# A change to a kernel

A Trainium2 kernel in raw Bass. Each change is traced through the code before it is run; then its result is given, and at the end why.

## The inputs

From the reference program:

~~~python
D_MODEL = 1024
BATCH = 1
SEQ = 256
DEPTH = 1
CTX_LEN = 256
GRID_W = 64
N_MIXERS = 2
EPS = 1e-6
N_MOD = 6
HG_EXPAND = 128
HG_HEADS = D_MODEL // HG_EXPAND
HG_DV = D_MODEL // HG_HEADS
HG_CHUNK = 64
N_HG_PROJ = 5
POOL_WINDOWS = (2, 4, 8, 16)
POOL_GROUPS = len(POOL_WINDOWS)
POOL_GDIM = D_MODEL // POOL_GROUPS
N_EXPERTS = 16
N_EXPERT_GROUPS = 4
EXPERTS_PER_GROUP = N_EXPERTS // N_EXPERT_GROUPS
TOP_K = 2
D_EXPERT = 256
DEPTH_2 = 4
CHUNK = 64
N_MIXERS_2 = 3
N_RET = (DEPTH_2 + 2) // 3
N_CONV = (DEPTH_2 + 1) // 3
N_SB = DEPTH_2 // 3
RET_HEADS = 4
RET_DK = D_MODEL // RET_HEADS
RET_DV = 2 * D_MODEL // RET_HEADS
ROPE_BASE = 10000.0
CONV_WIDTH = 31
SB_HEADS = 16
SB_DH = D_MODEL // SB_HEADS
SB_BLOCK = 128
D_FF = 4 * D_MODEL
_drawn_inputs = setup_inputs
def setup_inputs(seed=0):
    out = dict(first_inputs(seed))
    for name, value in second_inputs(seed + 1).items():
        if name != "x":
            out[name + "_2"] = value
    return out
def setup_inputs(seed=0):
    import zlib
    import numpy as np
    out = dict(_drawn_inputs(seed))
    spreads = {}
    factors = {'ctx': 3.501,
     'c_ctx': 4.236,
     'hg_lb_fwd': 2.786,
     'hg_lb_bwd': 2.729,
     'ret_q_norm_2': 3.88,
     'ret_k_norm_2': 3.925,
     'ret_gn_w_2': 4.004,
     'ret_gn_b_2': 7.964,
     'conv_pw1_b_2': 8.0,
     'conv_dw_b_2': 5.817,
     'conv_ln_w_2': 5.491,
     'conv_ln_b_2': 8.0,
     'conv_pw2_b_2': 7.091,
     'sb_q_norm_2': 8.0,
     'sb_k_norm_2': 26.847,
     'final_norm_2': 8.208}
    for name, (base, spread) in spreads.items():
        noise = np.random.default_rng([zlib.crc32(name.encode()), seed]).standard_normal(out[name].shape)
        drawn = base * np.exp(spread * noise) if base else spread * noise
        out[name] = __import__('jax').numpy.asarray(drawn.astype(out[name].dtype))
    for name, factor in factors.items():
        out[name] = (out[name] * factor).astype(out[name].dtype)
    return out
~~~

## The kernel

This version passes the check below. Parts that the changes do not touch are left out, as marked.

~~~python
from contextlib import ExitStack
import concourse.bass as bass
from concourse import mybir
F32 = mybir.dt.float32
F32R = mybir.dt.float32r
I32 = mybir.dt.int32
ALU = mybir.AluOpType
ACT = mybir.ActivationFunctionType
AX = mybir.AxisListType.X
MUL, ADD, SUB = ALU.mult, ALU.add, ALU.subtract
D = 1024
EPS = 1e-6
NEG = -1e30
NR, NS = 3, 4
# ... lines 15 to 30 left out
class Signal:
    def __init__(self, name, sem, table, counted):
        self.name, self.sem, self.table, self.n, self.counted = name, sem, table, 0, counted
# ... lines 34 to 37 left out
    def also(self, *event):
        if event:
            self.table[event] = self.n
    def at(self, *event):
        return self.sem, self.table[event] if self.counted else 1
    def last(self):
        return self.sem, self.n
class Landed:
    def __init__(self, sem):
        self.sem, self.n = sem, 0
    def __call__(self):
        self.n += 16
        return self.sem, 16
    def all(self, n):
        return self.sem, 16 * n
class Banks:
    def __init__(self, signals, place, freed):
        self.signals, self.place, self.freed = signals, place, freed
        self.turn, self.now = {}, {}
    def hold(self, pe, bank, *use):
        for name, value in self.freed.get(self.now.get(bank), ()):
            pe.wait_ge(self.signals[name].sem, value)
        self.now[bank] = use
        self.place[use] = bank
        return bank
    def next(self, pe, group, *use):
        k = self.turn.get(group, 0)
        self.turn[group] = k + 1
        return self.hold(pe, group[k % len(group)], *use)
    def of(self, *use):
        return self.place.get(use, 0)
    def free(self, use, *signals):
# ... lines 70 to 76 stand in the diff
    def plan(w, k0, nk, n0, nn):
        items.append((w[128 * k0:128 * (k0 + nk), n0:n0 + nn].rearrange("(k p) n -> p k n", p=128), nk, nn))
    def cols(w, n0, count):
        for j in range(count):
            plan(w, 0, 8, n0 + 256 * j, 256)
# ... lines 82 to 99 stand in the diff
        plan(wi, 4, 4, 1024 + 512 * c, 512)
    gate(0)
    gate(1)
# ... lines 103 to 151 left out
    for j in range(4):
        cols(I["sb_w_in_2"][0], 256 * j, 1)
        cols(I["sb_w_in_2"][0], 1024 + 256 * j, 1)
    rows(I["sb_w_out_2"][0], 8)
# ... lines 156 to 162 stand in the diff
        sb = lambda n, s, d=F32: ctx.enter_context(nc.sbuf_tensor(n, s, d))
        values = table.setdefault("values", {})
        signals = {}
        def signal(name):
            signals[name] = Signal(name, sem(name), values.setdefault(name, {}), "counted" in table)
            return signals[name]
        prj, trn, mm = signal("pe_project"), signal("pe_transpose"), signal("pe_product")
        whi_, ahi, aps, act = signal("act_weight_hi"), signal("act_hi"), signal("act_evacuate"), signal("act_other")
        wlv, vlo, vps, xr, vec = (signal("dve_weight_lo"), signal("dve_lo"), signal("dve_evacuate"),
                                  signal("dve_residual"), signal("dve_other"))
# ... lines 173 to 179 stand in the diff
        s_out = sem("out_landed")
        banks = Banks(signals, table.setdefault("place", {}), table.setdefault("freed", {}))
        bank = [ctx.enter_context(nc.psum_tensor(f"bank{i}", [128, 512], F32)) for i in range(8)]
        X = [sb(f"X{i}", [128, D])[:, :] for i in range(2)]
        raw = [sb(f"raw{i}", [128, 2048]) for i in range(NR)]
        whi = [sb(f"whi{i}", [128, 2048], F32R) for i in range(NS)]
        wlo = [sb(f"wlo{i}", [128, 2048], F32R) for i in range(NS)]
        HH, HL = sb("HH", [128, 4096], F32R), sb("HL", [128, 4096], F32R)
        YH, YL = sb("YH", [128, 2048], F32R), sb("YL", [128, 2048], F32R)
        CST = sb("CST", [128, C_END])
# ... lines 190 to 193 left out
        RBC = sb("RBC", [128, 256])
        MR = sb("MR", [4, 512])
        GI = sb("GI", [1, 8], I32)
        G1B, G2B = sb("G1B", [128, D]), sb("G2B", [128, D])
        ar = lambda o, n: ARENA[:, o:o + n]
        ident, ones, blk = CST[:, 0:128], CST[:, 128:256], CST[:, 256:384]
        f32 = lambda ap: ap.bitcast(F32)
# ... lines 201 to 209 stand in the diff
                turns = [NR, NR + 1] + turns
            if i == base["ret", 0]:
                turns = [t for t in turns if t < NR]
            turns.append(turns.pop(0))
            place.append(turns[-1])
# ... lines 215 to 228 stand in the diff
            r = 0
# ... lines 230 to 236 stand in the diff
        H8 = [eight(h[:, 0:2048]) for h in (HH, HL)]
        H16 = [eight(h[:, :]) for h in (HH, HL)]
        HX, HC = [h[:, :, 0:256] for h in H16], [h[:, :, 256:512] for h in H16]
        Y8 = [eight(h[:, :]) for h in (YH, YL)]
        eps = SM[:, 0:1]
# ... lines 242 to 255 stand in the diff
        rbc2 = twice(RBC[:, :])
        LB, LB1 = SM[:, 18:34], SM[:, 34:50]
        QO = eight(ar(0, 2048))
# ... lines 259 to 264 left out
        SC = [ar(12800 + 512 * i, 512) for i in range(2)]
        kd2 = two(ar(13824, 512))
# ... lines 267 to 272 stand in the diff
        HRS = SM[:, 50:54]
        PL = [ar(640 * i, 640) for i in range(2)]
# ... lines 275 to 355 left out
        def sync_program(sp):
            state, moe = {}, base["moe"]
            def load(i):
                if i >= len(items):
                    return
                src, nk, nn = items[i]
                if i == moe + 47:
                    sp.wait_ge(*vec.at("chosen"))
                    state["group"] = sp.value_load(GI[0:1, 0:1], min_val=0, max_val=3)
# ... lines 365 to 371 stand in the diff
            def load_mod(n):
                c, half = 4 + n // 2, n % 2
                if n >= 12:
# ... lines 375 to 386 stand in the diff
                src = I["w_mod"][0][512 * half:512 * half + 512, 512 * c:512 * c + 512]
                sp.dma_start(w.rearrange("p (k n) -> p k n", k=4), src.rearrange("(k p) n -> p k n", p=128)).then_inc(
# ... lines 389 to 413 stand in the diff
                    for n in range(12, 16):
                        load_mod(n)
                if i == moe + 15:
                    sp.wait_ge(*mm.at("mod_late", 11, 1))
                    sp.dma_start(FG, I["final_g"].rearrange("(o n) -> o n", o=1).to_broadcast([128, 1024])).then_inc(
                        *fgl())
                if i == moe + NR + 2:
                    sp.wait_ge(*xr.at("x", "hg", 0))
                    sp.dma_start(RW, I["router_w"].rearrange("(k p) e -> p k e", p=128)).then_inc(*router())
                    sp.dma_start(RB, I["router_b"].rearrange("(o e) -> o e", o=1).to_broadcast([128, 16])).then_inc(
                        *router())
                    sp.dma_start(G2B[:, :], bm[0:1, 5120:6144].to_broadcast([128, 1024])).then_inc(*gateb())
                    sp.dma_start(ar(8576, 776), I["consts"][:, C_MOE:C_MOE + 776]).then_inc(*router())
                for r in range(2):
                    if i == base["ret", r] + NR + 2:
                        quiet(BEFORE["ret", r])
                        sp.dma_start(ar(8192, 2048), I["consts"][:, C_RET:C_RET + 2048]).then_inc(*retc[r]())
                if i == base["conv"] + NR + 2:
                    quiet(BEFORE["conv"])
                    sp.dma_start(BO, I["conv_pw2_b_2"].to_broadcast([128, 1024])).then_inc(*convc())
                if i == base["sb"] + NR + 2:
                    quiet(BEFORE["sb"])
                    sp.dma_start(MSK, I["consts"][:, C_SB:C_SB + 384]).then_inc(*sbc())
                load(i)
            quiet(("ffn", 3))
            sp.dma_start(FN, I["final_norm_2"].rearrange("(o n) -> o n", o=1).to_broadcast([128, 1024])).then_inc(*finl())
            for i in range(2):
                sp.wait_ge(*vec.at("final", i))
                sp.dma_start(out[0, 128 * i:128 * i + 128, :], XN[i]).then_inc(s_out, 16)
            sp.wait_ge(s_out, 32)
        def tensor_program(pe):
            state = {"next": 0, "late": 0}
            def take():
# ... lines 447 to 457 stand in the diff
                return pe.matmul(ps, ll, rh, start=False, stop=stop)
            def proj_b(use, acts=None, n=256, ready=None, group=RING):
                a = acts or H8
                bs = [banks.next(pe, group, "b", use, m) for m in range(n // 256)]
                i, w = take()
                for k in range(8):
                    if ready is not None and k % 2 == 0:
                        pe.wait_ge(*(vlo, plo)[k // 2 % 2].at("n", ready, k // 2))
# ... lines 466 to 473 left out
                x.then_inc(*prj("item", i))
                prj.also("b", use)
            def proj_a(stage, acts, k0, begin, end):
# ... lines 477 to 489 left out
                x.then_inc(*prj("item", i))
# ... lines 491 to 494 left out
            def columns(k):
                src, n, off = pt[k]
                b = banks.next(pe, RING, "columns", k)
                pe.transpose(bank[b][:, 0:n], src[0:n, :], ident[0:n, 0:n]).then_inc(*trn("columns", k))
            def rms_rows(stage):
                banks.hold(pe, 0, "rms", stage)
                pe.wait_ge(*vec.at("rstd", stage))
                for i in range(2):
# ... lines 503 to 514 stand in the diff
                            x = pe.transpose(bank[b][:, 256 * m + 128 * i:256 * m + 128 * i + 128],
                                             xs[i][:, 128 * k:128 * k + 128], ident)
# ... lines 517 to 538 stand in the diff
                b = banks.next(pe, RING, "mod_cols", c)
                pe.wait_ge(*pmod.at("sums", c))
                if c // 2 in slot:
                    for k in range(4):
                        x = pe.matmul(bank[b][:, k:k + 1], acc[:, 128 * k:128 * k + 128], ones[:, 0:1], start=True, stop=True)
                else:
                    x = pe.matmul(bank[b][:, :], ones, acc, start=True, stop=True)
                x.then_inc(*trn("mod_cols", c))
            def unit_scores(u):
# ... lines 548 to 557 left out
                for h in range(2):
# ... lines 559 to 562 left out
                    x.then_inc(*trn("kdt", u, h))
# ... lines 564 to 613 left out
            def spread(p, b):
                banks.hold(pe, b, "hg_spread", p)
                pe.wait_ge(*vec.at("hg_scales", p))
                for h in range(2):
                    for t in range(2):
                        n = 2 * h + t
                        x = pe.matmul(bank[b][:, 128 * n:128 * n + 128], HRS[:, n:n + 1].to_broadcast([128, 128]), ident,
                                      start=True, stop=True)
                x.then_inc(*mm("hg_spread", p))
            def hgrn():
# ... lines 624 to 648 stand in the diff
                        for m in range(4):
                            if half == 0:
                                banks.hold(pe, m, "v", c, m)
                            for k in range(4):
                                q = 4 * half + k
                                cc = slice(128 * m, 128 * m + 128)
# ... lines 655 to 666 stand in the diff
                    p = READ_OUT.get(u)
                    unit_scores(u)
# ... lines 669 to 678 left out
                for j in range(4):
                    pe.wait_ge(*vlo.at("hg_y", j))
# ... lines 681 to 1052 left out
            ffn(2)
            ret(1)
            ffn(3)
# ... lines 1056 to 1078 stand in the diff
            def rstd(stage):
                ac.wait_ge(*vec.at("mean2", stage))
                ac.activation(ST[:, 12:14], ST[:, 10:12], ACT.Sqrt, bias=eps, scale=1.0 / D).then_inc(*act("rms", stage))
            def norm(stage, dst, shifted=False, late=False, ft=FT):
                if not late:
                    rstd(stage)
                for q in range(4):
                    ac.wait_ge(*(vec if shifted else vps).at("ft", stage, q))
                    ac.copy(dst[0][:, 2 * q:2 * q + 2, :], ft[:, 2 * q:2 * q + 2, :]).then_inc(*ahi("n", stage, q))
# ... lines 1088 to 1092 left out
            def unit_gate(u):
                p, d = u // 2, u % 2
                ac.wait_ge(*prj.at("b", ("z", u)))
                if u:
                    ac.wait_ge(*trn.at("kdt", u - 1, 1))
# ... lines 1098 to 1110 left out
            def unit_vec(u):
                d = u % 2
                last = 63 if d == 0 else 0
# ... lines 1114 to 1124 left out
            def products(n):
                ac.wait_ge(s_mod[n % 4], 16 * (n // 4 + 1))
                w = MRAW[n % 4].rearrange("p (k n) -> p k n", k=4)
                for k in range(4):
                    x = 4 * (n % 2) + k
                    ac.mul(w[:, k, :], w[:, k, :], cs[:, x, 0:1]).then_inc(*act("products", n))
            def hgrn():
                for k in range(1, 5):
                    load_rows(ac, k, rows)
                ac.wait_ge(*vps.at("columns", 0))
# ... lines 1135 to 1157 stand in the diff
                for j in range(4):
                    take()
                    ac.wait_ge(*prj.at("b", ("q", j)))
# ... lines 1161 to 1176 stand in the diff
                        banks.free(("v", c, m), aps)
                take()
# ... lines 1179 to 1181 left out
                def squares(p):
                    ac.wait_ge(*vps.at("hg_out", p))
                    ac.activation(HSQ, QO[:, 2 * p:2 * p + 2, :], ACT.Square).then_inc(*act("hg_sq", p))
# ... lines 1185 to 1192 left out
                def high(p):
                    s = slice(2 * p, 2 * p + 2)
                    ac.wait_ge(*vec.at("hg_y", p))
                    ac.copy(Y8[0][:, s, :], QO[:, s, :]).then_inc(*ahi("hg_y", p))
                for u in range(8):
                    p = READ_OUT.get(u)
                    ac.wait_ge(*trn.at("kdt", u, 0))
                    b = banks.of("kdt", u, 0)
                    ac.copy(KDT[:, 0, :, :], bank[b][:, :]).then_inc(*aps("kdt", u))
# ... lines 1202 to 1224 left out
            def moe():
                def mod_rows(c):
                    ac.wait_ge(*mm.at("mod_late", c, 1))
                    ac.copy((MR[:, :], G1B[0:4, 0:512])[c - 10], bank[(0, 2)[c - 10]][0:4, :]).then_inc(
                        *act("mod_rows", c))
                    banks.free(("mod_rows", c), act)
                def modulated(b, piece):
                    bk = banks.of("gather", b, piece)
                    ac.wait_ge(*mm.at("gather", b, piece))
                    if b:
                        ac.wait_ge(*vlo.at("h", b - 1, piece))
                    for k in range(4 * piece, 4 * piece + 4):
                        o = 128 * (k % 4)
                        ac.activation(FTB[:, 128 * k:128 * k + 128], bank[bk][:, o:o + 128], ACT.Identity,
                                      scale=MS[:, 16 + k:17 + k], bias=sh2[:, k:k + 1]).then_inc(*act("ftb", b, piece))
                    banks.free(("gather", b, piece), act)
# ... lines 1241 to 1251 left out
                def square(q):
# ... lines 1253 to 1258 left out
                    ac.copy(FT[:, 2 * q:2 * q + 2, :], bank[b][:, :]).then_inc(*aps("ft", "moe", q))
# ... lines 1260 to 1348 left out
                    ac.activation(SQ2[h8 % 2], bank[b][:, :], ACT.Square).then_inc(*aps("square", st, h8))
# ... lines 1350 to 1461 left out
                    ac.activation(SQ3[n % 2], bank[b][:, :], ACT.Square).then_inc(*aps("square", "sb", n))
# ... lines 1463 to 1522 left out
            ffn(3)
            rstd("final")
# ... lines 1525 to 1542 stand in the diff
            def columns(k):
                _, n, off = pt[k]
                b = banks.of("columns", k)
                ve.wait_ge(*trn.at("columns", k))
                ve.tensor_copy(PRM[:, off:off + n], bank[b][:, 0:n]).then_inc(*vps("columns", k))
                banks.free(("columns", k), vps)
            def rstd(stage, before, at=0):
                ve.wait_ge(*act.at("x2", before, at + 3))
                p = ST[:, at:at + 4].rearrange("p (i h) -> p i h", h=2)
                ve.tensor_tensor(ST[:, 10:12], p[:, :, 0], p[:, :, 1], ADD).then_inc(*vec("mean2", stage))
                ve.wait_ge(*act.at("rms", stage))
                ve.reciprocal(ST[:, 8:10], ST[:, 12:14]).then_inc(*vec("rstd", stage))
            def rms_rows(stage, before, at=0):
                rstd(stage, before, at)
                ve.wait_ge(*mm.at("rms", stage))
                ve.tensor_copy(RBC[:, :], bank[0][:, 0:256]).then_inc(*vps("rms", stage))
                banks.free(("rms", stage), vps)
                ve.wait_ge(*vps.last())
            def norm(stage, scale, shift, dst, before, at=0, late=False, ft_free=None):
                if not late:
                    rms_rows(stage, before, at)
                if ft_free == "moe":
                    ve.wait_ge(*ahi.at("h", 4, 1))
                elif ft_free is not None:
                    ve.wait_ge(*plo.at("n", ft_free, 3))
                def low_part(q):
                    kk = slice(2 * q, 2 * q + 2)
                    ve.wait_ge(*ahi.at("n", stage, q))
                    ve.tensor_tensor(dst[1][:, kk, :], FT[:, kk, :], f32(dst[0][:, kk, :]), SUB).then_inc(
                        *vlo("n", stage, q))
                for q in range(4):
                    b = banks.of("norm", stage, q)
                    ve.wait_ge(*trn.at("norm", stage, q))
                    for m in range(2):
                        k = 2 * q + m
                        src, sc = bank[b][:, 256 * m:256 * m + 256], scale[:, k:k + 1]
# ... lines 1579 to 1583 left out
                            x.then_inc(*vps("ft", stage, q))
# ... lines 1585 to 1612 left out
            def mod_cols(c):
                which, half = c // 2, c % 2
# ... lines 1615 to 1620 left out
                    ve.tensor_copy(TM, bank[b][:, 0:16]).then_inc(*vps("mod_cols", c))
# ... lines 1622 to 1627 left out
                    ve.tensor_tensor(o[:, :, 0], bank[b][:, 0:4], bb[:, :, 0], ADD).then_inc(*vps("mod_cols", c))
# ... lines 1629 to 1632 left out
                    ve.tensor_tensor(g, g, bank[b][:, :], ADD).then_inc(*vps("mod_cols", c))
                    banks.free(("mod_cols", c), vps)
            def unit_vec(u):
# ... lines 1636 to 1652 left out
                ref, last = (31, 63) if d == 0 else (32, 0)
# ... lines 1654 to 1672 left out
            def unit_scores(u):
# ... lines 1674 to 1682 left out
                ve.wait_ge(*trn.at("kdt", u, 1))
                ve.tensor_copy(KDT[:, 1, :, :], bank[b][:, :]).then_inc(*vps("kdt", u))
                banks.free(("kdt", u, 1), vps)
            def unit_state(u):
# ... lines 1687 to 1689 left out
                ve.wait_ge(*mm.at("state", u))
# ... lines 1691 to 1694 left out
                for n, c in enumerate(order):
                    for h in range(2):
                        b, o = (bs[2], 256 * h + 128 * (n // 2)) if c % 2 else (bs[h], 128 * (n + 1))
                        ve.wait_ge(vec.sem, vec.n - 1)
                        ve.scalar_tensor_tensor(SA[:, h, n + 1, :], SA[:, h, n, :],
                                                DEC[:, 8 * d + 4 * h + c:8 * d + 4 * h + c + 1], bank[b][:, o:o + 128],
                                                MUL, ADD).then_inc(*vec("state", u))
                for n in range(3):
                    banks.free(("state", u, n), vec)
            def hgrn():
                columns(0)
                ve.wait_ge(*act.at("cs"))
# ... lines 1707 to 1713 stand in the diff
                        ve.tensor_tensor(ft[:, 2 * q:2 * q + 2, :], two(bank[b][:, :]), rbc2, MUL).then_inc(
                            *vps("hat", stage, q))
# ... lines 1716 to 1721 stand in the diff
                def low_part(v, q):
                    stage, ft, dst = (("hg_x", FT, HX), ("hg_c", FTC, HC))[v]
                    kk = slice(2 * q, 2 * q + 2)
# ... lines 1725 to 1752 stand in the diff
                    mx, e0, e1 = SM[:, 50:58], SM[:, 58:66], SM[:, 66:74]
# ... lines 1754 to 1772 stand in the diff
                        ve.tensor_copy(VT[:, m, 512 * c:512 * c + 512], bank[m][:, :]).then_inc(*vps("v", c, m))
# ... lines 1774 to 1780 stand in the diff
                unit_vec(0)
                take()
                def mean(p):
                    b = banks.of("hg_sums", p)
# ... lines 1785 to 1787 left out
                def gated(p):
                    y = QO[:, 2 * p:2 * p + 2, :]
                    ve.wait_ge(*aps.at("g", p))
                    ve.scalar_tensor_tensor(y, y, prm("hg_gnorm", 0), two(HSG), MUL, MUL).then_inc(*vec("hg_gated", p))
# ... lines 1792 to 1794 left out
                def scaled(p):
# ... lines 1796 to 1800 left out
                    ve.wait_ge(*ahi.at("hg_y", p))
                    ve.tensor_tensor(Y8[1][:, y, :], QO[:, y, :], f32(Y8[0][:, y, :]), SUB).then_inc(*vlo("hg_y", p))
# ... lines 1803 to 1860 left out
                    ve.tensor_copy(FT[:, 2 * q:2 * q + 2, :], two(bank[b][:, :])).then_inc(*vps("ft", "moe", q))
# ... lines 1862 to 1934 left out
                ve.tensor_copy(CW[:, 0:4], bank[3][:, 0:4]).then_inc(*vps("weights"))
# ... lines 1936 to 1965 left out
                        ve.tensor_copy(CW[:, 4:20], bank[3][:, 260:276]).then_inc(*vps("weights"))
# ... lines 1967 to 2253 left out
            ve.wait_ge(*vec.last())
            ve.wait_ge(*finl.all(1))
            for i in range(2):
                ve.scalar_tensor_tensor(XN[i], X[i][:, :], ST[:, 8 + i:9 + i], FN, MUL, MUL).then_inc(*vec("final", i))
        def pool_program(po):
            def norm(stage, dst, ft=FT):
                for q in (1, 3):
                    kk = slice(2 * q, 2 * q + 2)
                    po.wait_ge(*ahi.at("n", stage, q))
                    po.tensor_tensor(dst[1][:, kk, :], ft[:, kk, :], f32(dst[0][:, kk, :]), SUB).then_inc(
                        *plo("n", stage, q))
            def own(ins):
                ins.then_inc(*pmod())
                po.wait_ge(*pmod.last())
            def row_sums(c):
                acc = MACC[c % 2]
                tiles = [MRAW[(2 * c - 8 + half) % 4] for half in range(2)]
                po.wait_ge(*act.at("products", 2 * c - 7))
# ... lines 2272 to 2274 left out
                if c >= 6:
                    po.wait_ge(*trn.at("mod_cols", c - 2))
                own(po.tensor_tensor(acc, tiles[0][:, 0:512], tiles[0][:, 512:1024], ADD))
# ... lines 2278 to 2284 stand in the diff
                norm(stage, H8)
        sync_program(nc.sync)
# ... lines 2287 to 2348 left out
~~~

## The check

Each version is built for the chip and then run in the instruction-level simulator with its race detector on. The run must end, and the outputs must be finite and agree with the reference within bounds. A version can fail by a data race, a semaphore race, a deadlock, NaN or inf, wrong values, a read of memory that it has not written, or a refusal by the build. The simulator fills memory that was never written with NaN and refuses most reads of bytes that still belong to an earlier tile. The race detector takes semaphore waits and drains, with what follows from them, as order. Queue order serves between TensorE's matmuls and transposes, except in the row-tile case below; on another engine it does not order a compute instruction's write after an earlier compute instruction's read, whatever the distance. It also counts as data races, when nothing orders them, two engines on one PSUM bank and 32-partition quadrant, reads included; two matmuls from different row tiles of one tiling mode into one bank and quadrant; and two Pool instructions in which different Q7 cores both read or both write the same 16 partitions, the cores being counted from each operand's start partition. A wait on an engine's compute instruction covers its earlier compute instructions. Most reads of SBUF or PSUM bytes last written under another tensor's name are refused, padding included.

## Change 1, to the kernel above

~~~diff
--- before.py
+++ after.py
@@ -70,7 +70,8 @@
         self.freed[use] = [(s.name, s.n) for s in signals]
 RING, SIDE = (4, 5, 6, 7), (1, 2, 3)
 OUT_GATE = (4, 6, 7, 7)
-MOD_SUMS = ((4,), (5,), (6,), (7,), (8, 9))
+MOD_FIRST = (0, 2, 1, 3)
+MOD_SUMS = ((4,), (5,), (6,), (7,), (8,), (9,))
 READ_OUT = {4: 0, 6: 1, 7: 2}
 def weights(I):
     items, base = [], {}
@@ -82,18 +83,11 @@
     def rows(w, nk, n0=0):
         for j in range(nk // 2):
             plan(w, 2 * j, 2, n0, 1024)
-    wm, wi = I["w_mod"][0], I["hg_w_in"][0]
-    whole = set()
-    def mod(c):
-        whole.update((len(items), len(items) + 1))
-        plan(wm, 0, 4, 512 * c, 512)
-        plan(wm, 4, 4, 512 * c, 512)
+    wi = I["hg_w_in"][0]
     def gate(u):
         cols(wi, 2048 + 1024 * (u % 2) + 256 * (u // 2), 1)
     def mark(name):
         base[name] = len(items)
-    for c in range(4):
-        mod(c)
     cols(wi, 0, 4)
     for c in range(2):
         plan(wi, 0, 4, 1024 + 512 * c, 512)
@@ -156,7 +150,7 @@
     ffn(2)
     ret(1)
     ffn(3)
-    return items, base, whole
+    return items, base
 def build(nc, I, out, table):
     with ExitStack() as ctx:
         sem = lambda n: ctx.enter_context(nc.semaphore(n))
@@ -173,7 +167,9 @@
         plo, pmod = signal("pool_lo"), signal("pool_modulation")
         s_mod = [sem(f"mod{i}_landed") for i in range(4)]
         s_ld = [sem(f"raw{i}_landed") for i in range(NR + 2)]
+        s_modf = [sem(f"mod_first{i}_landed") for i in range(4)]
         first, rows, xin, consts = (Landed(sem(n)) for n in ("first_landed", "rows_landed", "x_landed", "consts_landed"))
+        cin = Landed(sem("ctx_landed"))
         gateb, router, fgl = (Landed(sem(n)) for n in ("gate_landed", "router_landed", "final_g_landed"))
         retc = [Landed(sem(f"ret{i}_landed")) for i in range(2)]
         convc, sbc, finl = (Landed(sem(n)) for n in ("conv_landed", "sb_landed", "final_landed"))
@@ -201,9 +197,7 @@
         two = lambda ap: ap.rearrange("p (m n) -> p m n", m=2)
         eight = lambda ap: ap.rearrange("p (k n) -> p k n", k=8)
         twice = lambda ap: ap.rearrange("p (m n) -> p m n", m=1).to_broadcast([128, 2, 256])
-        items, base, whole = weights(I)
-        split_items = [i for i in range(len(items)) if i not in whole]
-        turn_of = {i: n for n, i in enumerate(split_items)}
+        items, base = weights(I)
         place, held, had, turns, newest = [], [], [], list(range(NR)), {}
         for i in range(len(items)):
             if i == base["moe"] + 7:
@@ -215,14 +209,6 @@
             held.append(newest.get(turns[-1]))
             newest[turns[-1]] = i
             had.append(place.count(turns[-1]))
-        due, n = [], NS - 1
-        for i in range(len(items)):
-            before = sum(1 for j in split_items[:n] if j < i)
-            due.append([])
-            while (n < len(split_items) and n < before + NS
-                   and all(w < i for w in whole if w <= split_items[n] - NR)):
-                due[i].append(n)
-                n += 1
         wlow = lambda i: wlv.at("w", i)
         col, pt, at = {}, [], 0
         for k, group in enumerate(PARAMS):
@@ -230,7 +216,7 @@
             for what, n in group:
                 col.setdefault(what, at + r)
                 r += n
-            pt.append((ar(5000 if k == 0 else 7000 + 128 * k, 128), r, at))
+            pt.append((ar(2048 + 128 * k, 128), r, at))
             at += r
         prm = lambda name, i, n=1: PRM[:, col[name] + i:col[name] + i + n]
         XC = [ar(12288 + 1024 * i, 1024) for i in range(2)]
@@ -242,14 +228,14 @@
         RW, RB, LT = ar(12544, 128), ar(12672, 16), SM[:, 176:192]
         XN = [ar(1024 * i, 1024) for i in range(2)]
         TMPA = [XN[1][:, 512 * i:512 * i + 512] for i in range(2)]
-        FT, FTC = eight(ar(2048, 2048)), eight(ar(8192, 2048))
+        FT, FTC = eight(ar(2048, 2048)), eight(ar(4096, 2048))
         ST = SM[:, 160:176]
         cs = SM[:, 2:18].rearrange("p (v k) -> p k v", v=2)
         CSv = CS[:, :].rearrange("p (k v) -> p k v", v=4)
         MODT = SM[:, 80:144].rearrange("p (v t) -> p v t", t=16)
         TM = SM[:, 208:224]
         slot = {0: 0, 1: 1, 3: 2, 4: 3}
-        MRS = [MR[:, :], ar(5400, 512)[0:4, :]]
+        MRS = [MR[:, :], G2B[0:4, 512:1024]]
         MS = SM[:, 224:256]
         sh1 = MODT[:, 0, :].rearrange("p (t v) -> p v t", v=2)
         sh2 = MODT[:, 2, :].rearrange("p (t v) -> p v t", v=2)[:, 0, :]
@@ -267,6 +253,8 @@
         DEC = SM[:, 144:160]
         HSQ, HSG = ar(9216, 512), ar(9728, 512)
         MRAW = [ar(o, 2048) for o in (10240, 6144, 8192, 12288)]
+        MFIRST = [r[:, :] for r in raw[0:3]] + [ar(o, 2048) for o in (0, 10240, 6144, 8192, 4096)]
+        HXX = ar(14336, 512)
         MACC = [ar(14336, 512), G2B[:, 0:512]]
         raw += [ar(12688, 2048), ar(5632, 2048)]
         MLATE = [ar(o, 2048) for o in (4352, 6400, 10240, 12688)]
@@ -365,7 +353,9 @@
                 if moe + 47 <= i < moe + 60 and i != moe + 49:
                     src = src(state["group"])
                 if held[i] is not None:
-                    sp.wait_ge(*(prj.at("item", held[i]) if held[i] in whole else wlow(held[i])))
+                    sp.wait_ge(*wlow(held[i]))
+                elif i < NR:
+                    sp.wait_ge(*prj.at("mod_rows", MOD_FIRST[i // 2]))
                 elif place[i] >= NR:
                     sp.wait_ge(*mm.at("mod_late", 11, 1))
                 sp.dma_start(raw[place[i]][:, :].rearrange("p (k n) -> p k n", k=nk), src).then_inc(s_ld[place[i]], 16)
@@ -375,12 +365,9 @@
                     sp.wait_ge(*mm.at("out", 7))
                 elif n >= 4:
                     sp.wait_ge(*pmod.at("tile", n - 4))
-                elif n == 1:
-                    sp.wait_ge(*vps.at("columns", 4))
-                elif n == 2:
-                    sp.wait_ge(*vlo.at("n", "hg_c", 2))
-                    sp.wait_ge(*plo.at("n", "hg_c", 3))
-                elif n == 3:
+                elif n < 3:
+                    sp.wait_ge(*prj.at("mod_rows", MOD_FIRST[2 + n // 2]))
+                else:
                     sp.wait_ge(*trn.at("norm", "hg_c", 3))
                     sp.wait_ge(*act.at("x2", "hg_c", 7))
                 w = MRAW[n % 4] if n < 12 else MLATE[n - 12]
@@ -389,25 +376,38 @@
                     s_mod[n % 4], 16)
             def quiet(stage):
                 sp.wait_ge(*xr.at("x", stage, 3))
+            def load_first(j):
+                for half in range(2):
+                    w = I["w_mod"][0][512 * half:512 * half + 512, 512 * MOD_FIRST[j]:512 * MOD_FIRST[j] + 512]
+                    sp.dma_start(MFIRST[2 * j + half].rearrange("p (k n) -> p k n", k=4),
+                                 w.rearrange("(k p) n -> p k n", p=128)).then_inc(s_modf[j], 16)
             sp.dma_start(CST[:, C_ID:C_ID + 128], I["consts"][:, C_ID:C_ID + 128]).then_inc(*first())
             load_rows(sp, 0, first)
-            for i in range(NR):
-                load(i)
+            load_first(0)
+            load_first(1)
             for i in range(2):
                 sp.dma_start(X[i], I["x"][0, 128 * i:128 * i + 128, :]).then_inc(*xin())
+            load_first(2)
+            load_first(3)
+            load(0)
             for i in range(2):
-                sp.dma_start(XC[i], I["ctx"][0, 128 * i:128 * i + 128, :]).then_inc(*xin())
-            for i in range(NR, 13):
-                load(i)
+                sp.dma_start(XC[i], I["ctx"][0, 128 * i:128 * i + 128, :]).then_inc(*cin())
+            load(1)
             load_mod(0)
             load_mod(1)
+            load(2)
+            load_mod(2)
+            load(3)
             sp.dma_start(CST[:, 128:], I["consts"][:, 128:C_END]).then_inc(*consts())
+            load_mod(3)
+            for i in range(4, 6):
+                load(i)
             bm = I["b_mod"]
             sp.dma_start(G1B[:, :], bm[0:1, 2048:3072].to_broadcast([128, 1024])).then_inc(*gateb())
             sp.dma_start(LT, I["consts"][:, C_LT:C_LT + 16]).then_inc(*router())
-            for i in range(13, len(items)):
-                if i == 14 or 16 <= i < 20:
-                    n = 2 if i == 14 else 2 * i - 28
+            for i in range(6, len(items)):
+                if 6 <= i < 10:
+                    n = 2 * i - 8
                     load_mod(n)
                     load_mod(n + 1)
                 if i == moe + 2:
@@ -447,11 +447,8 @@
                 i = state["next"]
                 state["next"] += 1
                 nk = items[i][1]
-                if i in whole:
-                    pe.wait_ge(s_ld[place[i]], 16 * had[i])
-                    return i, [raw[place[i]][:, :].rearrange("p (k n) -> p k n", k=nk)]
                 pe.wait_ge(*wlow(i))
-                return i, [w[turn_of[i] % NS][:, :].rearrange("p (k n) -> p k n", k=nk) for w in (whi, wlo)]
+                return i, [w[i % NS][:, :].rearrange("p (k n) -> p k n", k=nk) for w in (whi, wlo)]
             def mm3(ps, lh, ll, rh, rl, start, stop):
                 pe.matmul(ps, lh, rh, start=start, stop=False)
                 pe.matmul(ps, lh, rl, start=False, stop=False)
@@ -503,12 +500,15 @@
                     x = pe.matmul(bank[0][:, 128 * i:128 * i + 128], ST[:, 8 + i:9 + i].to_broadcast([128, 128]), ident,
                                   start=True, stop=True)
                 x.then_inc(*mm("rms", stage))
-            def norm(stage, xs, before=None, late=False):
+            def norm(stage, xs, before=None, late=False, apart=()):
                 for q in range(4):
                     if before is not None:
                         pe.wait_ge(*xr.at("x", before, q // 2))
                         pe.wait_ge(*xr.at("x", before, 2 + q // 2))
-                    b = banks.next(pe, RING, "norm", stage, q)
+                    if q < len(apart):
+                        b = banks.hold(pe, apart[q], "norm", stage, q)
+                    else:
+                        b = banks.next(pe, RING, "norm", stage, q)
                     for m in range(2):
                         for i in range(2):
                             k = 2 * q + m
@@ -517,22 +517,22 @@
                     x.then_inc(*trn("norm", stage, q))
                 if not late:
                     rms_rows(stage)
-            def mod_rows(c):
+            def mod_rows(j):
+                c = MOD_FIRST[j]
                 b = banks.next(pe, SIDE, "mod_rows", c)
-                if c == 0:
+                if j == 0:
                     pe.wait_ge(*vec.at("cs"))
-                for half in range(2):
-                    i, (w,) = take()
-                    for k in range(4):
-                        x = pe.matmul(bank[b][0:4, :], f32(CSv[:, 4 * half + k, :]), w[:, k, :], start=half == 0 and k == 0,
-                                      stop=half == 1 and k == 3)
-                    x.then_inc(*prj("item", i))
-                prj.also("mod_rows", c)
-            def mod_cols(c):
+                pe.wait_ge(s_modf[j], 32)
+                for k in range(8):
+                    w = MFIRST[2 * j + k // 4][:, 512 * (k % 4):512 * (k % 4) + 512]
+                    x = pe.matmul(bank[b][0:4, :], f32(CSv[:, k, :]), w, start=k == 0, stop=k == 7)
+                x.then_inc(*prj("mod_rows", c))
+            def mod_cols(j):
+                c = MOD_FIRST[j]
                 b = banks.next(pe, SIDE, "mod_cols", c)
                 pe.wait_ge(*act.at("mod_rows", c))
                 for k in range(4):
-                    x = pe.transpose(bank[b][:, 4 * k:4 * k + 4], MRS[c % 2][:, 128 * k:128 * k + 128], ident[0:4, 0:4])
+                    x = pe.transpose(bank[b][:, 4 * k:4 * k + 4], MRS[j % 2][:, 128 * k:128 * k + 128], ident[0:4, 0:4])
                 x.then_inc(*trn("mod_cols", c))
             def mod_sums(c):
                 acc = MACC[c % 2]
@@ -624,25 +624,29 @@
                 pe.wait_ge(*first.all(9))
                 columns(0)
                 mod_rows(0)
-                pe.wait_ge(*xin.all(4))
-                norm("hg_x", X, late=True)
-                rms_rows("hg_x")
-                mod_rows(1)
-                mod_cols(0)
-                norm("hg_c", XC, late=True)
-                rms_rows("hg_c")
-                mod_rows(2)
-                mod_cols(1)
                 pe.wait_ge(*rows.all(16))
                 for k in range(1, 5):
                     columns(k)
+                mod_rows(1)
+                pe.wait_ge(*xin.all(2))
+                norm("hg_x", X, late=True)
+                mod_cols(0)
+                mod_cols(1)
+                mod_rows(2)
+                rms_rows("hg_x")
                 mod_rows(3)
                 mod_cols(2)
                 mod_cols(3)
                 for j in range(4):
                     proj_b(("q", j), H16, 256, "hg_x" if j == 0 else None)
-                pe.wait_ge(*vlo.at("n", "hg_c", 2))
-                pe.wait_ge(*plo.at("n", "hg_c", 3))
+                    if j == 0:
+                        pe.wait_ge(*cin.all(2))
+                        norm("hg_c", XC, late=True, apart=SIDE)
+                        rms_rows("hg_c")
+                pe.wait_ge(*consts.all(1))
+                for n in MOD_SUMS[0]:
+                    mod_sums(n)
+                pe.wait_ge(*vlo.at("n", "hg_c", 3))
                 for c in range(2):
                     for half in range(2):
                         i, w = take()
@@ -655,12 +659,11 @@
                                 x = mm3(bank[m][:, :], H16[0][:, q, cc], H16[1][:, q, cc], w[0][:, k, :], w[1][:, k, :],
                                         q == 0, q == 7)
                         x.then_inc(*prj("item", i))
-                        for n in MOD_SUMS[2 * c + half]:
+                        for n in MOD_SUMS[2 * c + half + 1]:
                             mod_sums(n)
                     prj.also("v", c)
-                pe.wait_ge(*consts.all(1))
                 proj_b(("z", 0), H16, 512)
-                for n in MOD_SUMS[4]:
+                for n in MOD_SUMS[5]:
                     mod_sums(n)
                 proj_b(("z", 1), H16, 512)
                 for u in range(8):
@@ -1056,23 +1059,21 @@
             assert state["next"] == len(items)
         def scalar_program(ac):
             state = {"next": 0}
-            def split(n):
-                if n >= len(split_items):
+            def split(i):
+                if i >= len(items):
                     return
-                i = split_items[n]
                 ac.wait_ge(s_ld[place[i]], 16 * had[i])
-                if n >= NS:
-                    ac.wait_ge(*prj.at("item", split_items[n - NS]))
-                ac.copy(whi[n % NS][:, :], raw[place[i]][:, :]).then_inc(*whi_("w", i))
+                if i >= NS:
+                    ac.wait_ge(*prj.at("item", i - NS))
+                ac.copy(whi[i % NS][:, :], raw[place[i]][:, :]).then_inc(*whi_("w", i))
             def take(count=1):
                 for _ in range(count):
-                    i = state["next"]
                     state["next"] += 1
-                    for n in due[i]:
-                        split(n)
+                    split(state["next"] + NS - 2)
             def square_half(x, n, stage=None):
                 ac.wait_ge(*act.last())
-                ac.activation(XN[0][:, 0:512], x, ACT.Square, accum_out=ST[:, n:n + 1]).then_inc(*act("x2", stage, n))
+                square = HXX if stage in ("hg_x", "hg_c") else XN[0][:, 0:512]
+                ac.activation(square, x, ACT.Square, accum_out=ST[:, n:n + 1]).then_inc(*act("x2", stage, n))
             def sum_squares(xs, stage, at=0):
                 for q in range(4):
                     square_half(xs[q // 2][:, 512 * (q % 2):512 * (q % 2) + 512], at + q, stage)
@@ -1135,23 +1136,34 @@
                 ac.activation(SM[:, 2:18], prm("c", 0, 16), ACT.Silu).then_inc(*act("silu"))
                 ac.wait_ge(*act.last())
                 ac.copy(CSv[:, :, 0:2], cs).then_inc(*act("cs"))
-                ac.wait_ge(*xin.all(4))
+                def mod_out(j):
+                    c = MOD_FIRST[j]
+                    ac.wait_ge(*prj.at("mod_rows", c))
+                    if j >= 2:
+                        ac.wait_ge(*trn.at("mod_cols", MOD_FIRST[j - 2]))
+                    b = banks.of("mod_rows", c)
+                    ac.copy(MRS[j % 2], bank[b][0:4, :]).then_inc(*act("mod_rows", c))
+                    banks.free(("mod_rows", c), act)
+                def normed(q):
+                    ac.wait_ge(*vec.at("ft", "hg_x", q))
+                    ac.copy(HX[0][:, 2 * q:2 * q + 2, :], FT[:, 2 * q:2 * q + 2, :]).then_inc(*ahi("n", "hg_x", q))
+                mod_out(0)
+                ac.wait_ge(*xin.all(2))
                 sum_squares(X, "hg_x")
                 rstd("hg_x")
+                mod_out(1)
+                mod_out(2)
+                normed(0)
+                normed(1)
+                split(0)
+                ac.wait_ge(*cin.all(2))
                 sum_squares(XC, "hg_c", 4)
-                rstd("hg_c")
-                for c in range(4):
-                    take(2)
-                    ac.wait_ge(*prj.at("mod_rows", c))
-                    if c >= 2:
-                        ac.wait_ge(*trn.at("mod_cols", c - 2))
-                    b = banks.of("mod_rows", c)
-                    ac.copy(MRS[c % 2], bank[b][0:4, :]).then_inc(*act("mod_rows", c))
-                    banks.free(("mod_rows", c), act)
-                split(0)
-                norm("hg_x", HX, shifted=True, late=True)
+                mod_out(3)
+                normed(2)
+                normed(3)
                 split(1)
                 split(2)
+                rstd("hg_c")
                 for d in range(2):
                     ac.wait_ge(*vec.at("lb_max", d))
                     ac.activation(SM[:, 58:74], SM[:, 58:74], ACT.Exp).then_inc(*act("lb", d))
@@ -1161,16 +1173,18 @@
                     b = banks.of("b", ("q", j), 0)
                     ac.activation(QO[:, 2 * j:2 * j + 2, :], bank[b][:, :], ACT.Silu).then_inc(*aps("q", j))
                     banks.free(("b", ("q", j), 0), aps)
-                    if j == 0:
+                    if j == 2:
                         norm("hg_c", HC, shifted=True, late=True, ft=FTC)
-                    if j >= 2:
-                        products(2 * j - 4)
-                        products(2 * j - 3)
+                    if j != 2:
+                        n = (0, 1, 1, 2)[j]
+                        products(2 * n)
+                        products(2 * n + 1)
                 for c in range(2):
                     for half in range(2):
                         take()
-                        products(4 + 4 * c + 2 * half)
-                        products(5 + 4 * c + 2 * half)
+                        if 2 * c + half < 3:
+                            products(6 + 4 * c + 2 * half)
+                            products(7 + 4 * c + 2 * half)
                     ac.wait_ge(*prj.at("v", c))
                     for m in (1, 3):
                         ac.copy(VT[:, m, 512 * c:512 * c + 512], bank[m][:, :]).then_inc(*aps("v", c, m))
@@ -1525,18 +1539,15 @@
             assert state["next"] == len(items)
         def vector_program(ve):
             state = {"next": 0}
-            def split(n):
-                if n < len(split_items):
-                    i = split_items[n]
+            def split(i):
+                if i < len(items):
                     ve.wait_ge(*whi_.at("w", i))
-                    ve.tensor_tensor(wlo[n % NS][:, :], raw[place[i]][:, :], f32(whi[n % NS][:, :]), SUB).then_inc(
+                    ve.tensor_tensor(wlo[i % NS][:, :], raw[place[i]][:, :], f32(whi[i % NS][:, :]), SUB).then_inc(
                         *wlv("w", i))
             def take(count=1):
                 for _ in range(count):
-                    i = state["next"]
                     state["next"] += 1
-                    for n in due[i]:
-                        split(n)
+                    split(state["next"] + NS - 2)
             def own(ins):
                 ins.then_inc(*vec())
                 ve.wait_ge(*vec.last())
@@ -1707,7 +1718,6 @@
                 ve.tensor_tensor(CSv[:, :, 2:4], cs, f32(CSv[:, :, 0:2]), SUB).then_inc(*vec("cs"))
                 def normalized(v):
                     stage, ft = (("hg_x", FT), ("hg_c", FTC))[v]
-                    rms_rows(stage, stage, 4 * v)
                     for q in range(4):
                         b = banks.of("norm", stage, q)
                         ve.wait_ge(*trn.at("norm", stage, q))
@@ -1716,6 +1726,7 @@
                         banks.free(("norm", stage, q), vps)
                 def modulated(v, q):
                     stage, ft = (("hg_x", FT), ("hg_c", FTC))[v]
+                    ve.wait_ge(*vps.at("hat", stage, q))
                     for k in (2 * q, 2 * q + 1):
                         ve.tensor_scalar(ft[:, k, :], ft[:, k, :], MS[:, 8 * v + k:8 * v + k + 1], sh1[:, v, k:k + 1], MUL,
                                          ADD).then_inc(*vec("ft", stage, q))
@@ -1725,28 +1736,33 @@
                     ve.wait_ge(*ahi.at("n", stage, q))
                     ve.tensor_tensor(dst[1][:, kk, :], ft[:, kk, :], f32(dst[0][:, kk, :]), SUB).then_inc(
                         *vlo("n", stage, q))
-                take(8)
-                normalized(0)
-                normalized(1)
-                mod_cols(0)
-                mod_cols(1)
+                def scales_of(half):
+                    for v in range(2):
+                        o = 8 * v + 4 * half
+                        sc = MODT[:, 1, :].rearrange("p (t v) -> p v t", v=2)[:, v, 4 * half:4 * half + 4]
+                        own(ve.scalar_tensor_tensor(MS[:, o:o + 4], sc, 1.0, prm("norm1_g", 4 * half, 4), ADD, MUL))
                 for k in range(1, 5):
                     columns(k)
+                rstd("hg_x", "hg_x")
+                mod_cols(0)
                 mod_cols(2)
-                mod_cols(3)
-                for v in range(2):
-                    sc = MODT[:, 1, :].rearrange("p (t v) -> p v t", v=2)[:, v, :]
-                    own(ve.scalar_tensor_tensor(MS[:, 8 * v:8 * v + 8], sc, 1.0, prm("norm1_g", 0, 8), ADD, MUL))
+                scales_of(0)
+                ve.wait_ge(*mm.at("rms", "hg_x"))
+                ve.tensor_copy(RBC[:, :], bank[0][:, 0:256]).then_inc(*vps("rms", "hg_x"))
+                banks.free(("rms", "hg_x"), vps)
+                ve.wait_ge(*vps.last())
+                normalized(0)
                 modulated(0, 0)
                 modulated(0, 1)
                 split(0)
                 low_part(0, 0)
+                mod_cols(1)
+                mod_cols(3)
+                scales_of(1)
                 modulated(0, 2)
                 modulated(0, 3)
                 low_part(0, 2)
                 split(1)
-                for q in range(4):
-                    modulated(1, q)
                 split(2)
                 for d, name in enumerate(("hg_lb_fwd", "hg_lb_bwd")):
                     a0, a1 = prm(name, 0, 8), prm(name, 8, 8)
@@ -1754,19 +1770,31 @@
                     own(ve.tensor_tensor(mx, a0, a1, ALU.max))
                     ve.tensor_tensor(e0, a0, mx, SUB).then_inc(*vec())
                     ve.tensor_tensor(e1, a1, mx, SUB).then_inc(*vec("lb_max", d))
+                    if d == 0:
+                        rstd("hg_c", "hg_c", 4)
                     ve.wait_ge(*act.at("lb", d))
                     own(ve.tensor_tensor(mx, e0, e1, ADD))
                     own(ve.reciprocal(mx, mx))
                     own(ve.tensor_tensor(LB[:, 8 * d:8 * d + 8], e0, mx, MUL))
                     own(ve.tensor_tensor(LB1[:, 8 * d:8 * d + 8], e1, mx, MUL))
                 take()
-                low_part(1, 0)
-                low_part(1, 2)
-                take(3)
+                ve.wait_ge(*mm.at("rms", "hg_c"))
+                ve.tensor_copy(RBC[:, :], bank[0][:, 0:256]).then_inc(*vps("rms", "hg_c"))
+                banks.free(("rms", "hg_c"), vps)
+                ve.wait_ge(*vps.last())
+                normalized(1)
+                for q in range(4):
+                    modulated(1, q)
+                take(2)
+                for q in range(4):
+                    low_part(1, q)
+                take()
+                for n in MOD_SUMS[0]:
+                    mod_cols(n)
                 for c in range(2):
                     for half in range(2):
                         take()
-                        for n in MOD_SUMS[2 * c + half]:
+                        for n in MOD_SUMS[2 * c + half + 1]:
                             mod_cols(n)
                     ve.wait_ge(*prj.at("v", c))
                     for m in (0, 2):
@@ -1774,7 +1802,7 @@
                         banks.free(("v", c, m), vps)
                 take()
                 ve.wait_ge(*consts.all(1))
-                for n in MOD_SUMS[4]:
+                for n in MOD_SUMS[5]:
                     mod_cols(n)
                 for d in range(2):
                     own(ve.memset(SC[d], 0.0))
@@ -2278,7 +2306,6 @@
                 pmod.also("tile", 2 * c - 8)
                 pmod.also("sums", c)
             norm("hg_x", HX)
-            norm("hg_c", HC, FTC)
             for c in range(4, 10):
                 row_sums(c)
             for stage in (("ret", 0), ("ffn", 0), "conv", ("ffn", 1), "sb", ("ffn", 2), ("ret", 1), ("ffn", 3)):
~~~

### Trace

1. Hunks in order.
- `MOD_FIRST = (0, 2, 1, 3)`; `MOD_SUMS` becomes six one-entry groups.
- `weights`: the eight `w_mod` items and `whole` go, so indices fall by 8.
- Semaphores `s_modf[0..3]` and `cin` are added.
- `split_items`, `turn_of` and `due` go.
- `pt[k]` moves to arena 2048+128k, `FTC` to 4096, `MRS[1]` to `G2B[0:4, 512:1024]`; `MFIRST` and `HXX` (14336) are new.
- SP: guards in `load` and `load_mod`, `load_first`, and a new issue order.
- PE: `take`, `norm(apart=)`, `mod_rows(j)`, `mod_cols(j)`, the hgrn prologue, `mod_sums` positions.
- ACT: `split`/`take`, the square target, `mod_out`, `normed`, `products` positions.
- DVE: `split`/`take`, `scales_of`, separate rms copies, four low parts of hg_c.
- Pool: `norm("hg_x", HX)` stays, the hg_c one goes.

2. Memory of the first modulation. `MFIRST` is raw0, raw1 (j=0), raw2, 0 (j=1), 10240, 6144 (j=2), 8192, 4096 (j=3). The slice of `raw[0:3]` is taken before `raw +=`. Each `s_modf[j]` gets two DMAs and PE waits for 32, the full sum, so no partial count can pass. Items 0, 1, 2 go to raw0, raw1, raw2, and `MOD_FIRST[i // 2]` gives columns 0, 0, 2: exactly the readers of those raws. `load_mod(0)` and `(1)` overwrite 10240 and 6144 after `MOD_FIRST[2]`; `load_mod(2)` overwrites 8192 after `MOD_FIRST[3]`. All match.

3. Does 0..2047 collide with `QO`? ACT writes `QO` after `prj.at("b", ("q", j))`, later on PE than `mod_rows(1)`. Does 4096..6143 collide with `FTC`? DVE writes it in `normalized(1)` after `mm.at("rms", "hg_c")`, and PE issues `mod_rows(3)` before that rms; the Trainium skill (TensorE page) has matmuls start and complete in program order. `FTC` ends where `MRAW[1]` starts.

4. `pt` at 2048..2687 lies under `FT`. DVE runs `columns(0)` to `columns(4)`, each waiting for its transpose, before it writes `FT` in `normalized(0)`. Ordered.

5. `HXX` is `MACC[0]`. ACT orders its own squares with `act.last()`. Pool writes `MACC[0]` in `row_sums(4)` after `act.at("products", 1)`, which ACT issues after both square sums. `MRS[1]` and `MACC[1]` are disjoint halves of `G2B`; `mod_out(3)` waits for the transpose of column 2 before rewriting `MRS[1]`, and `mod_out(2)` waits for that of column 0 before rewriting `MRS[0]`.

6. SIDE banks by hand: rows c0 in 1, rows c2 in 2, cols c0 in 3, cols c2 in 1, rows c1 in 2, rows c3 in 3, cols c1 in 1, cols c3 in 2. Then norm hg_c q0, q1, q2 hold 1, 2, 3, and q3 takes RING. RING: columns 4,5,6,7,4; norm hg_x 5,6,7,4; q0 5; hg_c q3 6; q1 7, q2 4, q3 5; sums 4 to 8 in 6,7,4,5,6; z0 in 7,4; sum 9 in 5; z1 in 6,7. Every holder passes through `hold`, which waits for the previous use's `freed` entry. The free for columns 0 to 3 is in lines left out that the diff does not alter.

7. Deadlock in the prologue? PE `mod_cols(3)` needs `act.at("mod_rows", 3)`. ACT reaches `mod_out(3)` after `normed(0)`, `normed(1)`, `split(0)` and the ctx squares. `normed(1)` needs DVE `modulated(0, 1)`, which needs columns c0, c2 and rms hg_x, all earlier on PE. `split(0)` needs `load(0)`, whose wait is `mod_rows` c0. SP then issues ctx without a further wait. DVE waits for cols c3 only after `low_part(0, 0)`, which `normed(0)` feeds. No cycle.

8. `rstd("hg_c")` on ACT waits for DVE's mean2, which DVE reaches after `split(2)`; ACT has issued `split(1)` and `split(2)` by then. DVE gives `lb_max` 0 before that `rstd`, so ACT's later Exp also proceeds. PE `rms_rows("hg_c")` follows q0, whose inputs are `wlow(0)` and the hg_x low parts. `load_mod(3)` waits for the hg_c transposes, and `load(3)`, issued before it, needs only `wlow(0)`. Hence `split(3)` is not blocked.

9. Steady trips, item against split. ACT j=0: `split(3)`, products 0,1. j=1: `split(4)` after item 0, products 2,3. j=2: `split(5)`, then norm hg_c. j=3: `split(6)`, products 4,5. `load(6)` stands behind `load_mod(4)` and `(5)`, which need tiles 0,1, hence products 1 from j=0. `load(7)` needs tile 2, hence products 3. `load(8)` needs tile 4, hence products 5 and `mod_cols(4)`'s matmuls, now before v on PE. `load(9)` needs row sum 7, products 7, issued in the first v half before `split(9)`. Products end with 10,11 at `2 * c + half == 2`; sums 9 follow z0. No cycle; twelve products in all.

10. DVE at j=2: could `take(2)` block ACT's norm? DVE has already issued all `modulated(1, q)` before `take(2)`, and ACT issues `split(5)` before its norm. `low_part(1, q)` then follows ACT's copies. DVE takes 1+2+1 before v, ACT four: equal. `wlo[i % NS]` is rewritten only after `whi_`, which itself waited for item i-4.

11. Scratch reuse on DVE. `RBC` is rewritten for hg_c after DVE itself waited `vps.at("hat", "hg_x", 3)` in `modulated(0, 3)`, so the earlier reads are finished; a queue alone would not give that order. `ST[:, 8:10]` is rewritten after `mm.at("rms", "hg_x")`. `ST[:, 12:14]` is rewritten by ACT after mean2 of hg_c, behind the first reciprocal on the `vec` count.

12. Values: c = 0,1 are shift, 2,3 scale. `scales_of(0)` follows c0 and c2 and covers k = 0..3; `modulated(0, 0)` and `(0, 1)` use just these. `scales_of(1)` follows c1 and c3. `modulated(1, q)` comes later. `MS` columns 8v+4half match the read at 8v+k. The body of DVE `mod_cols` is left out; before the change, the read of `MODT` also followed it directly.

13. Removed Pool part: PE now waits `vlo.at("n", "hg_c", 3)`, and DVE writes all four low parts in order. HX's low parts were waited for in q0. `FTC` readers are thus finished before the v matmuls, so `VT`, written over `FTC` after them, is safe. `mod_sums(4)` uses `ones` after the moved `consts.all(1)`.

14. No fault is found. The riskiest access is `FTC` over `MFIRST[7]`, closed by `ve.wait_ge(*mm.at("rms", "hg_c"))`. Left-out lines that might name removed tables are the residual risk. The forecast is a pass.

Verdict before the run: it passes the check (chance of passing: 86 in 100).

### Result

The version passed the check. It also gave the right result on a Trainium2 chip.

## Why change 1 passed

A near version failed with a data race:

~~~text
RaceCondition: Single-core race (core 0)
READ(CST) without proper synchronization with prior op WRITE(CST) that updates consts_landed to 16, but this READ only waited on consts_landed >= 0. The prior op is SDMA packets on HWDGE queue of SP (qSPDynamicHW) engines 0,1,2,3,4,5,6,7,8,9,10,11,12,13,14,15 (#31 on engine 0).
Prior Instruction I-91 :  SP DMACopy out=[dt.float32@CST_set+128:[[1792, 128], [1, 1664]]] in=[dt.float32@in_consts_set+128:[[5016, 128], [1, 1664]]] queue=qSPDynamicHW mode=Copy oob_is_err=True cce_op=AluOpType.bypass single_packet=False ant_dge_precooked=True  update:S[consts_landed]+=16
[cut]
~~~

From that version to this one:

~~~diff
--- before.py
+++ after.py
@@ -399,8 +399,8 @@
             load_mod(2)
             load(3)
+            sp.dma_start(CST[:, 128:], I["consts"][:, 128:C_END]).then_inc(*consts())
             load_mod(3)
             for i in range(4, 6):
                 load(i)
-            sp.dma_start(CST[:, 128:], I["consts"][:, 128:C_END]).then_inc(*consts())
             bm = I["b_mod"]
             sp.dma_start(G1B[:, :], bm[0:1, 2048:3072].to_broadcast([128, 1024])).then_inc(*gateb())
@@ -644,4 +644,5 @@
                         norm("hg_c", XC, late=True, apart=SIDE)
                         rms_rows("hg_c")
+                pe.wait_ge(*consts.all(1))
                 for n in MOD_SUMS[0]:
                     mod_sums(n)
@@ -662,5 +663,4 @@
                             mod_sums(n)
                     prj.also("v", c)
-                pe.wait_ge(*consts.all(1))
                 proj_b(("z", 0), H16, 512)
                 for n in MOD_SUMS[5]:
~~~

The easiest place to break was the PE read of `ones`, which is `CST[:, 128:256]`. The change puts `mod_sums(4)` before the v loop; since `slot` has no 2, it multiplies by the whole of `ones`. The passing version keeps it right with `pe.wait_ge(*consts.all(1))` directly before `for n in MOD_SUMS[0]:`.

The near version had that wait only before `proj_b(("z", 0), H16, 512)`, after sums 4 to 8, and issued the load later, behind `load(5)`. The message names the `CST` load I-91 and a read that waited on `consts_landed >= 0`, that is, not at all. The reading instruction is cut; likely it is the matmul of `mod_sums(4)`.

The kernel before the change also read `ones` ahead of its wait. Likely cover there: `products(1)` followed the split of item 13, whose load SP issued after the constants, and a DMA's semaphore write lands after earlier writes of its SDMA engine (the Trainium skill's DMA page). After the change `products(1)` follows only `split(3)`, loaded before the constants, so that chain is gone.

The rule comes from the check and the message: a read of the bytes of a DMA on SP's queue, as here, needs a wait that covers its completion. The near version on a chip: not run.

The trace in hindsight. The forecast was right. Step 13 has the deciding line: `mod_sums(4)` comes after "the moved `consts.all(1)`". It gives this one sentence, does not show that the old implicit order through item 13 was lost, and step 14 ranks the `FTC` overlay as riskiest instead. Recounted and right: the SIDE and RING banks of step 6, the `MFIRST` places of step 2, the twelve products of step 9. Step 6 (the frees of columns 0 to 3) and step 12 (the body of DVE `mod_cols`) rested on left-out lines; the passing run settles those doubts for the simulator, and the chip run gave the right result.

To carry over. When a change moves a consumer earlier or reorders loads, check each constant it reads for a wait on that constant's own landing semaphore, because cover that came only through a later load on the same queue may be lost.
